# A change to a kernel

A Trainium2 kernel in raw Bass. Each change is traced through the code before it is run; then its result is given, and at the end why.

## The inputs

From the reference program:

~~~python
D_MODEL = 1024
BATCH = 1
SEQ = 512
DEPTH = 2
CTX_LEN = 256
GRID_W = 64
EPS = 1e-6
ROPE_BASE = 10000.0
Q_BLOCK = 128
f32 = jnp.float32
H_A = 4
DH_A = 64
DV_A = 2 * DH_A
A_W = H_A * DV_A
H_B = 4
DH_B = 128
B_W = H_B * DH_B
GDN_CHUNK = 64
CONV_K = 5
H_C = 8
DH_C = 128
WIN_R = 8
WIN_C = 16
MIX_ODD = H_C * DH_C
MIX_EVEN = A_W + B_W
EVEN_IN = 3 * A_W + 4 * B_W + 4 * H_B
EVEN_CUTS = [A_W, 2 * A_W, 3 * A_W, 3 * A_W + 3 * B_W, 3 * A_W + 4 * B_W]
FF_HIDDEN = ((8 * D_MODEL // 3 + 255) // 256) * 256
N_EVEN = (DEPTH + 1) // 2
N_ODD = DEPTH // 2
N_MIXERS = 3
PLE_DIM = 256
D_FF = 4 * D_MODEL
RMS_EPS = 1e-6
SC_WIDTH = 3
ATTN_HEAD_DIM = 128
ATTN_HEADS_PER_GROUP = D_MODEL // ATTN_HEAD_DIM
DILATED_PATTERNS = ((128, 1), (512, 4), (2048, 16))
N_ATTN_GROUPS = len(DILATED_PATTERNS)
ROPE_THETA = 500000.0
ROPE_DIM = ATTN_HEAD_DIM // 4
D_RNN = 1280
N_LRU_BLOCKS = 10
LRU_BLOCK = D_RNN // N_LRU_BLOCKS
LRU_CONV_WIDTH = 4
LRU_C = 8.0
_drawn_inputs = setup_inputs
def setup_inputs(seed=0):
    out = dict(first_inputs(seed))
    for name, value in second_inputs(seed + 1).items():
        if name != "x":
            out[name + "_2"] = value
    return out
def setup_inputs(seed=0):
    import zlib
    import numpy as np
    out = dict(_drawn_inputs(seed))
    spreads = {}
    factors = {'norm_mix': 7.424,
     'norm_ffn': 4.554,
     'diff_qk_gain': 8.0,
     'diff_lambda': 8.0,
     'diff_subln': 52.936,
     'gdn_norm': 8.0,
     'na_qk_gain': 8.0,
     'na_rpb': 64.0,
     'norm_ple_2': 200.0,
     'norm_mix_2': 7.492,
     'norm_mlp_2': 33.485,
     'p_2': 8.0,
     'attn_w_qkv_2': 3.185,
     'attn_w_o_2': 3.198,
     'ple_w_gate_2': 8.0,
     'ple_w_proj_2': 8.0}
    for name, (base, spread) in spreads.items():
        noise = np.random.default_rng([zlib.crc32(name.encode()), seed]).standard_normal(out[name].shape)
        drawn = base * np.exp(spread * noise) if base else spread * noise
        out[name] = __import__('jax').numpy.asarray(drawn.astype(out[name].dtype))
    for name, factor in factors.items():
        out[name] = (out[name] * factor).astype(out[name].dtype)
    return out
~~~

## The kernel

This version passes the check below. Parts that the changes do not touch are left out, as marked.

~~~python
from contextlib import ExitStack
import numpy as np
import concourse.bass as bass
from concourse import mybir
P = 128
D = 1024
KD = D // P
LAT, CTX = 512, 256
T = LAT + CTX
NT = T // P
HD = 128
FF = 2816
# ... lines 13 to 16 left out
H_EVEN, H_ODD = 4, 8
# ... lines 18 to 20 left out
LEVELS = 7
LAST = LEVELS - 1
R_CY, R_X, R_Y = 3 * (LAST - 1) + 2, 2 + 3 * (LAST - 2) + 2, 2 + 3 * (LAST - 1)
# ... lines 24 to 38 left out
def shape_constants():
# ... lines 40 to 69 left out
    for b in range(LAST):
# ... lines 71 to 74 left out
    c["levels"] = np.stack(lev, 1).reshape(P, LAST * 2 * P)
# ... lines 76 to 87 left out
CONST_PARTS = [("ident", P), ("ones", P), ("sel32", 34), ("half", P), ("rotA", P), ("upto", 2 * P),
               ("near", GRID), ("dil", 2 * P), ("cosA", LAT), ("sinA", LAT),
               ("levels", LAST * 2 * P), ("invp", 1)]
# ... lines 91 to 97 left out
MOD_FIRST, MOD_STEPS = 16, 5
# ... lines 99 to 128 left out
def views(nc, ctx):
    def sb(name, width):
        return ctx.enter_context(nc.sbuf_tensor(name, [P, width], F32))
    m = {}
    x, h, o = sb("resid", KD * T), sb("hid_in", KD * T), sb("mixed", KD * T)
# ... lines 134 to 137 left out
    small = sb("small", SMALL)
    psl = ctx.enter_context(nc.psum_tensor("ps_lin", [P, 2, 1024], F32))
    psc = ctx.enter_context(nc.psum_tensor("ps_c", [P, 1024], F32))
    psd = ctx.enter_context(nc.psum_tensor("ps_d", [P, 1024], F32))
    def cut(t, at, *dims):
        n = int(np.prod(dims))
        v = t[:, at:at + n]
        if len(dims) == 2:
            v = v.rearrange("p (a b) -> p a b", a=dims[0])
        if len(dims) == 3:
            v = v.rearrange("p (a b c) -> p a b c", a=dims[0], b=dims[1])
        return v
# ... lines 150 to 157 left out
    m["levels"] = cut(const, CONST_AT["levels"][0], LAST, 2, P).bitcast(mybir.dt.uint32)
# ... lines 159 to 161 left out
    m["psl"], m["psc"], m["psd"] = psl, psc, psd
    at = [0]
    def sm(name, *dims):
        m[name] = cut(small, at[0], *dims)
        at[0] += int(np.prod(dims))
    sm("eps", 1); sm("epsl", 1); sm("SC", KD, 32); sm("MOD", 2 * 48, 2); sm("MA", 8, KD)
    sm("dgain", 1); sm("lam", 4); sm("e_la", NT, 8); sm("e_beta", NT, 8); sm("e_g", NT, 8)
    sm("nalog", 8); sm("gt", NT, 16); sm("Z", 4); sm("MX", 4); sm("RZ", 4); sm("NM", 4)
    sm("cw", CONV); sm("RC", NRES)
    assert at[0] <= SMALL - 72, at[0]
    m["W0"] = cut(big, 5120, 4, KD * LAT)
    m["TURN0"], m["ROWS0"] = cut(o, 0, 2, LAT), cut(o, 2 * LAT, 16, 4, 2)
    m["WX"] = cut(x, 0, KD, LAT)
    m["AT"] = [cut(x, KD * LAT, LAT)] + [cut(x, KD * LAT + i * LAT, LAT) for i in (2, 3)]
    m["DG"] = cut(x, KD * LAT + LAT, 4, P)
    m["F"] = cut(big, 0, 8, T)
    m["V"] = cut(big, 8 * T, NT, 512)
    m["FB"] = cut(big, 9216, 16, T)
    m["WG"], m["GR"] = cut(big, 21504, KD, 32), cut(big, 21760, T)
    m["QN"], m["KN"] = cut(o, 4 * T, T), cut(o, 5 * T, T)
    m["VH"] = cut(o, 6 * T, NT, P)
    m["ROT"], m["ROWS"] = cut(o, 7 * T, LAT), cut(o, 7 * T + LAT, 4 * MOD_STEPS, 4, 2)
    m["PR"] = [m["SQ"][:, 0, :], m["SQ"][:, 1, :], m["RS"][:, 0, :], m["RS"][:, 1, :]]
    m["CX"], m["CY"] = cut(big, 0, T), cut(big, 4 * T, T)
    m["PT"], m["PTC"] = cut(big, 21504, NT, LAT), cut(big, 21504 + NT * LAT, 2, CTX)
    m["gL"], m["gX"], m["gY"] = (cut(h, i * 1536, 12, P) for i in range(3))
    m["gq"], m["gk"], m["gv"] = ([cut(t, i * T, T) for t in (x, big)] for i in range(3))
    m["kt"], m["gS"] = cut(big, 2304, NT, P), cut(big, 3072, 12, P)
    m["aqk"], m["nwT"], m["bv"] = (cut(big, 4608 + i * 1536, 12, P) for i in range(3))
# ... lines 191 to 197 stand in the diff
    gaps = [cut(t, 0, KD, T)[:, 4 * i:4 * i + 4, LAT:T] for t in (h, x) for i in range(2)]
    def weight_places(places):
        return [{n: cut(t, at + u, 4, w) for n, u, w in (("11+22", 0, P), ("sum", 512, 2 * P), ("21-11", 1536, P),
                                                         ("12-22", 2048, P))} for t, at in places]
    up_sums = [cut(big, 16896 + 1536 * i, 4, T // 2) for i in range(5)]
    up_weights = weight_places([(o, 0), (o, 2560)])
    up_parts = [cut(big, 24576 + 384 * i, T // 2) for i in range(2)] + [cut(o, 5120 + 384 * i, T // 2) for i in range(2)]
    mlp = (gaps + [cut(big, 24576, 4, LAT // 2)], weight_places([(big, 16384), (big, 18944)]),
           [cut(big, 21504 + 256 * i, LAT // 2) for i in range(4)])
    ple = ([cut(big, 1024 * i, 4, LAT // 2) for i in range(5)],) + mlp[1:]
    m["PJ"], m["RSP"] = cut(big, 5120, KD, LAT), cut(big, 23552, LAT)
    m["STR"] = {"up0": (up_sums, up_weights, up_parts),
                "up1": ([v[:, :, 0:LAT // 2] for v in up_sums], up_weights, [v[:, 0:LAT // 2] for v in up_parts]),
                "mup0": mlp, "mup1": mlp, "ple0": ple, "ple1": ple,
                "sc_in": (mlp[0], weight_places([(big, 4096), (big, 6656)]), mlp[2]),
                "dil": (mlp[0], mlp[1], mlp[2])}
    m["PROD"] = [psc[:, LAT:1024], psl[:, 1, LAT:1024], psl[:, 0, 0:LAT], psl[:, 0, LAT:1024], psl[:, 1, 0:LAT],
                 psd[:, LAT:1024], psd[:, 0:LAT]]
    m["PRODQ"] = [psl[:, 1, 0:256], psl[:, 0, 768:1024], psl[:, 0, 0:256], psl[:, 0, 256:512], psl[:, 0, 512:768],
                  psd[:, 512:768], psl[:, 1, 512:768]]
    m["TMP"], m["GT"] = cut(big, 22528, 2, LAT), cut(big, 23552, 2, LAT)
    def pair_sums(hid, width, place):
        hw, v = width // 2, []
        for p in range(hid.shape[1] // 2):
            t, at = place(p)
            b12, b21 = hid[:, 2 * p, hw:width], hid[:, 2 * p + 1, 0:hw]
            v.append([b12, b21] + [t[:, at + i * hw:at + (i + 1) * hw] for i in range(3)])
        return v
    m["DOWN"] = {}
    for name, width in (("down0", T), ("down1", LAT)):
        m["DOWN"][name] = (m["HID"], width, m["STR"]["up" + name[-1]],
                           pair_sums(m["HID"], width, lambda p: (h, 1152 * p) if p < 5 else (big, 16896 + 1152 * (p - 5))))
    for name in ("mdown0", "mdown1"):
        m["DOWN"][name] = (m["HIDM"], LAT, mlp,
                           pair_sums(m["HIDM"], LAT, lambda p: (o, 768 * p) if p < 8 else (h, 768 * (p - 8))))
    m["WV"], m["WV1"] = cut(ring, 0, KD, LAT), cut(big, 0, KD, 2 * P)
    m["FQ"], m["FK"], m["VO"] = cut(big, 0, 2, LAT), cut(big, 1024, 2, T), cut(big, 10240, NT, D)
    m["BM"] = cut(big, 16384, H_ODD, 14, GRID)
    m["NQN"] = [cut(big, 23552, LAT), cut(big, 2560, LAT)]
    m["NKN"] = [cut(big, 24064, T), cut(big, 3072, T)]
    m["SB"], m["NPT"] = cut(big, 3840, 4, T), cut(big, 6912, NT, LAT)
    m["FS"], m["CT"], m["RS2"] = cut(big, 0, 6, LAT), cut(big, 3072, 2, LAT), cut(big, 9216, LAT)
    m["DQ"], m["DR"] = cut(big, 22528, 2, LAT), cut(big, 3072, 6, LAT)
    m["DV"], m["WV0"] = cut(big, 6144, 3, LAT), cut(big, 0, KD, P)
    m["DPT"] = cut(big, 7680, NT, P)
    m["DSB"] = cut(big, 8448, 4, T)
    m["DC"], m["DS"], m["DT"] = cut(big, 11520, LAT), cut(big, 12032, LAT), cut(big, 12544, 4, LAT)
    m["band"] = cut(big, 14592, (2 * NRES - 1) * P)
    return m
BIG = 25600
SMALL = 880
RBW = 3784
AFTER = {"ffn0": "even_out", "ffn1": "odd_out", "mlp2": "sc_out", "mlp3": "dil_out"}
AFTER_PLE = {"mix3": 0, "final": 1}
H_COUNT = {n: KD * (i + 1) for i, n in enumerate(NORMS)}
SUMS = KD - 2
GATE_PIECES = KD + 2
MM_COUNT = {n: KD + i for i, n in enumerate(NORMS)}
ACC_COUNT = {n: SUMS * i for i, n in enumerate(NORMS)}
LATE = ("mix2", "mlp2", "ple2", "mix3", "mlp3", "ple3")
SC_ORDER = [c for k in range(KD) for c in (KD + k, 2 * KD + k, k)]
TILES = [[4, 5, 0, 1, 2, 3], [5, 4, 3, 2, 1, 0]]
TWO_PI = [6.28125, 0.0019354820251464844, -1.7484556025237907e-07]
class Sems:
    def __init__(self, nc, ctx):
        self.nc, self.ctx, self.made = nc, ctx, {}
    def __getattr__(self, name):
        if name not in self.made:
            self.made[name] = self.ctx.enter_context(self.nc.semaphore(name))
        return self.made[name]
class Chain:
    def __init__(self, eng, sem):
        self.eng, self.sem, self.n, self.steps = eng, sem, 0, 0
    def __call__(self, ins):
        ins.then_inc(self.sem, 1)
        self.n = self.n + 1
        self.steps += 1
        self.eng.wait_ge(self.sem, self.n)
# ... lines 276 to 284 left out
def network(nc, a):
    with ExitStack() as ctx:
        m = views(nc, ctx)
        s = Sems(nc, ctx)
        X, H, O, psl, psc, psd = (m[k] for k in ("X", "H", "O", "psl", "psc", "psd"))
# ... lines 290 to 292 left out
        SIDE = whole(psd)
# ... lines 294 to 297 left out
        SUMS0 = [whole(psc), whole(psd)]
# ... lines 299 to 309 left out
        def _(sp):
            def load(dst, src, sem):
                sp.dma_start(dst, src).then_inc(sem, 16)
# ... lines 313 to 370 left out
            def mod_fill(n):
                if n == MOD_STEPS * H_EVEN:
# ... lines 373 to 383 left out
            for h in range(H_EVEN):
                n = MOD_STEPS * h
                mod_fill(n + 1)
                if h + 1 < H_EVEN:
                    sp.wait_ge(buf_full[1], BUFS["even_b"] + 2 * h + 1)
                    fill_cols(ew, 0, EVEN_B + (h + 1) * 512)
                for j in range(2, MOD_STEPS + 1):
                    mod_fill(n + j)
                if h + 1 < H_EVEN:
                    sp.wait_ge(buf_full[0], BUFS["even_b"] + 2 * h + 2)
                    fill_cols(ew, 1, EVEN_B + (h + 1) * 512 + 256)
            def reload_x():
                sp.wait_ge(s.o_new, 2 * H_EVEN - 1)
                sp.wait_ge(s.r_l, 2 * H_EVEN)
                sp.wait_ge(s.r_kq_out, 2 * H_EVEN)
                sp.wait_ge(s.r_ops, OPS_STEPS * (H_EVEN - 1) + 3)
# ... lines 400 to 543 left out
        def _(pe):
# ... lines 545 to 575 left out
            def cols_phase(name, iters, width, src=H, norm_of=None, conv=False, ahead=0):
                f, b = FILLS[name], BUFS[name]
                def two(i, first):
                    for sl in range(2):
                        pe.wait_ge(ring_full[sl], 32 * (f + i + 1))
                        for n in range(2):
# ... lines 582 to 585 left out
                            product(n, b + 2 * i + sl, [(WC[sl][:, k, n * P:(n + 1) * P], src[:, k, :])
# ... lines 587 to 591 left out
            def down_phase(name, over=True):
                st, base, ev, groups = DOWN[name]
                src, width, (_, weights, _), sums = m["DOWN"][name]
# ... lines 595 to 601 left out
                for q in range(4 * G):
# ... lines 603 to 627 left out
                    four(5, ws["sum"][:, :, 0:P], lambda p: src[:, 2 * p + 1, hw:width])
                    four(2, ws["sum"][:, :, P:2 * P], lambda p: src[:, 2 * p, 0:hw])
# ... lines 630 to 736 left out
            def gather(rows):
                n = 2 * rows.shape[1]
                for a in range(4):
                    last = mm(psd[32 * a:32 * a + 32, 0:n].rearrange("p (c r) -> p c r", r=2), m["sel32"][:, 0:32],
# ... lines 741 to 749 left out
            pe.wait_ge(s.mod_turn, 4)
# ... lines 751 to 766 left out
            for u, v in parts(T):
                for k in range(KD):
                    j = k % 4
                    last = mm(psd[32 * j:32 * j + 32, u:v], m["WG"][:, k, :], H[:, k, u:v], start=(k < 4), stop=(k >= 4))
            last.then_inc(s.g_raw, 1)
            def gates():
                pe.wait_ge(s.g_act, 1)
                for t in range(NT):
                    last = mm(psd[:, t * 16:(t + 1) * 16], m["GR"][:, t * P:(t + 1) * P], m["sel32"][:, 0:16], start=True, stop=True)
# ... lines 776 to 778 left out
            pe.wait_ge(s.g_ready, 4)
            for d in range(2):
                last = mm(psd[:, 512 + d * 24:512 + d * 24 + 24].rearrange("p (t h) -> p t h", t=NT),
                          m["upto"][:, d, :], m["e_la"][:, :, 4 * d:4 * d + 4], start=True, stop=True)
# ... lines 783 to 785 left out
            pe.wait_ge(s.g_ready, 6)
# ... lines 787 to 792 left out
            def mod_slot(h, j):
                if j == MOD_STEPS:
                    pe.wait_ge(s.mod_new, h)
                    pe.wait_ge(s.mod_turn, 4 + MOD_STEPS * (h + 1))
                    gather(m["ROWS"])
                else:
                    pe.wait_ge(s.mod_out, 4 + MOD_STEPS * h + j)
                    pe.wait_ge(s.mod_full, 16 * (MOD_STEPS * h + j + 1))
                    modulate(psd[:, LAT:2 * LAT], m["WX"])
            with pe.Fori(0, H_EVEN) as h:
# ... lines 803 to 863 left out
            pe.wait_ge(s.mod_new, H_EVEN)
# ... lines 865 to 871 left out
            def delta_decay(n, d, places):
                pe.wait_ge(s.r_rb, 2 * n + d + 1)
                over_tokens(places, m["gD"][:, d * NT:(d + 1) * NT, :].rearrange("p a b -> p (a b)"))\
# ... lines 875 to 881 left out
            def delta_head(h):
                gq, gk, gv, qg = (m[k][h % 2] for k in ("gq", "gk", "gv", "qg"))
                n = h + 1 if h + 1 < H_EVEN else None
# ... lines 885 to 907 left out
                for t in range(NT):
                    c = slice(t * P, (t + 1) * P)
                    last = mm(psd[:, c], gk[:, c], gq[:, c], start=True, stop=True)
                last.then_inc(s.r_kq, 1)
# ... lines 912 to 936 left out
                def last_products(d):
                    lo, up = CORNER[d]
                    c = 3 * (LAST - 1) + d
                    pe.wait_ge(s.r_y, R_Y * h + 2 + 3 * (LAST - 1) - 1 + d)
# ... lines 941 to 946 left out
                def last_updates(d):
                    lo, up = CORNER[d]
                    c = 3 * (LAST - 1) + d
# ... lines 950 to 957 left out
                for e in range(1, LEVELS):
                    if e == LAST:
# ... lines 960 to 968 left out
                    if n is not None and e == 2:
                        pe.wait_ge(s.r_kq_out, 2 * h + 2)
# ... lines 971 to 989 left out
                for i in range(NT):
# ... lines 991 to 1002 left out
                    for d in range(2):
# ... lines 1004 to 1009 left out
                        mm(psl[:, d, 512:512 + P], m["gu"][:, d, :], m["aqk"][:, j, :], start=(i == 0), stop=True)\
# ... lines 1011 to 1017 left out
            for h in range(H_EVEN):
                delta_head(h)
            pe.wait_ge(s.r_u_out, 12 * H_EVEN)
            pe.wait_ge(s.r_state, 12 * H_EVEN)
            pe.wait_ge(s.r_o, 12 * H_EVEN)
            pe.wait_ge(s.o_new, 2 * H_EVEN - 1)
            begun("even_out", 0, 0, 2, T)
            delta_out_sums(H_EVEN - 1, whole(psc))
            begun("even_out", 0, 2, KD - 1, T)
            pe.wait_ge(s.o_new, 2 * H_EVEN)
# ... lines 1028 to 1040 left out
            def raw_k(h, k0, k1):
                for k in range(k0, k1):
                    for u, v in parts(T):
                        last = mm(psd[:, u:v], WC[h % 2][:, k, P:2 * P], H[:, k, u:v], start=(k == 0), stop=(k == KD - 1))
                if k1 == KD:
                    last.then_inc(s.a_lin, 1)
            def late_values(h, t0, t1):
# ... lines 1048 to 1052 left out
                for t in range(t0, t1):
                    last = steps(psd[:, t * P:(t + 1) * P],
# ... lines 1055 to 1098 left out
            for h in range(H_ODD):
# ... lines 1100 to 1103 left out
                if h + 1 < H_ODD:
                    pe.wait_ge(s.a_raw, 2 * h + 4)
                    mean_square(h + 1, 0, psd)
                turn(g)
                scores(g + 3)
                if h + 1 < H_ODD:
                    pe.wait_ge(s.a_ln, 2 * h + 3)
                    mean_square(h + 1, 1, psd)
                if h + 2 < H_ODD:
                    raw_q(h + 2, psd[:, LAT:2 * LAT])
# ... lines 1114 to 1165 left out
            def dil_scores(h, i):
                ps = [psc, psd][i % 2]
# ... lines 1168 to 1184 left out
            def dil_values(h, i):
# ... lines 1186 to 1188 left out
                steps(psd[:, i * P:(i + 1) * P], [(v, DPT[:, bl, :]) for bl, v in enumerate(vals)])\
# ... lines 1190 to 1194 left out
            def dil_head(h, before):
                def slot(g):
# ... lines 1197 to 1246 left out
                    if first:
                        pe.wait_ge(s.l_rs, 1)
                        for t in range(NRES):
                            last = mm(psd[:, t:t + 1], m["RSP"][:, t * P:(t + 1) * P], ident[:, 0:1], start=True, stop=True)
# ... lines 1251 to 1289 left out
        def tiles(v):
            return v.rearrange("p (t c) -> p t c", c=P)
        def half(v, d):
            return v[:, d * NT:(d + 1) * NT, :]
# ... lines 1294 to 1301 left out
        def _(act):
            fn = act.activation
            chain = Chain(act, s.act_step)
            def copies(name, iters, dst, width):
                b = BUFS[name]
                with act.Fori(0, iters) as i:
                    for sl in range(2):
                        act.wait_ge(buf_full[0], b + 2 * i + sl + 1)
                        fn(flat(dst)[:, ds((4 * i + 2 * sl) * width, width)], psl[:, 0, 0:width], ACT.Copy)\
# ... lines 1311 to 1313 left out
            def rstd(todo, scale, ready, sem):
                for dst, src, count in todo:
                    act.wait_ge(ready, count)
                    chain(fn(dst, src, ACT.Ln, bias=m["eps"], scale=scale))
                for dst, src, count in todo:
                    fn(dst, dst, ACT.Exp, scale=-0.5).then_inc(sem, 1)
# ... lines 1320 to 1379 left out
            fn(m["GR"], psd[:, 0:T], ACT.Copy).then_inc(s.g_act, 1)
# ... lines 1381 to 1384 left out
            act.wait_ge(s.g_ready, 3)
            fn(m["e_beta"], m["gt"][:, :, 0:8], ACT.Sigmoid).then_inc(s.g_act, 1)
            logs()
            chain(fn(m["e_la"], m["e_la"], ACT.Exp))
            fn(m["e_la"], m["e_la"], ACT.Ln, bias=1.0).then_inc(s.g_act, 1)
            fn(m["nalog"], m["rows"][:, 256:264], ACT.Exp).then_inc(s.g_act, 1)
            act.wait_ge(s.g_ready, 2)
# ... lines 1392 to 1399 left out
            def mod_rows(h, j):
                act.wait_ge(s.mod_mm, 4 + MOD_STEPS * h + j + 1)
                act.wait_ge(s.mod_turn, 4 + MOD_STEPS * h + max(j - 2, 0))
                fn(m["AT"][j % 3], psd[:, LAT:2 * LAT], ACT.Copy).then_inc(s.mod_out, 1)
            def diff_head(h):
# ... lines 1405 to 1420 left out
                for i in range(NT):
# ... lines 1422 to 1426 left out
                    if i < 4:
                        fn(PT[:, :, i * P:(i + 1) * P], tiles(psc[:, 0:T]), ACT.Copy).then_inc(s.d_pt, 1)
                    else:
                        fn(m["PTC"][:, :, (i - 4) * P:(i - 3) * P], tiles(psc[:, LAT:T]), ACT.Copy)\
# ... lines 1431 to 1439 left out
            chain.loop(H_EVEN, 3, diff_head)
            gS, gD = m["gS"], m["gD"]
            def gate_of(h):
                act.wait_ge(s.r_kq, h + 1)
                act.wait_ge(s.r_sq, 2 * h + 2)
                fn(m["gk"][h % 2], flat(m["FB"])[:, (12 + h) * T:(13 + h) * T], ACT.Silu).then_inc(s.r_gate, 1)
            def silu(n, j):
# ... lines 1447 to 1449 left out
                if n and j:
                    act.wait_ge(s.o_new, H_EVEN + n - 1)
                fn(m[("gq", "gk", "gv")[j]][n % 2], flat(m["FB"])[:, (4 * j + n) * T:(4 * j + n + 1) * T], ACT.Silu)\
                    .then_inc(s.r_conv if j == 2 else s.r_silu, 1)
            def log_of(n, j, places):
                act.wait_ge(s.r_ss, 2 * n + j + 1)
                if n and j == 0:
                    act.wait_ge(s.o_new, H_EVEN + n - 1)
# ... lines 1458 to 1466 left out
            def exp_gate(n):
                act.wait_ge(s.r_gh, n + 1)
                fn(m["eg"][n % 2], m["gh"][n % 2], ACT.Exp).then_inc(s.r_eg, 1)
# ... lines 1470 to 1474 left out
            def exp_decay(n, d):
                act.wait_ge(s.r_diff, 2 * n + d + 1)
                fn(gD[:, d * NT:(d + 1) * NT, :], gD[:, d * NT:(d + 1) * NT, :], ACT.Exp).then_inc(s.r_decay, 1)
            def out_squares(h):
                act.wait_ge(s.r_o, 12 * (h + 1))
                if h + 1 < H_EVEN:
                    act.wait_ge(s.r_ss, 2 * h + 3)
                fn(SQ[:, 0, :], m["gv"][h % 2], ACT.Square).then_inc(s.r_osq, 1)
            def out_log(h, places):
                act.wait_ge(s.r_oms, h + 1)
                act.wait_ge(s.r_norm, 2 * min(h + 2, H_EVEN))
# ... lines 1486 to 1491 left out
            def delta_head(h):
                n = h + 1 if h + 1 < H_EVEN else None
                if h:
                    out_squares(h - 1)
                    logs()
                act.wait_ge(s.r_vt, h + 1)
                fn(half(m["bv"], 1), tiles(psl[:, 0, 0:T]), ACT.Copy).then_inc(s.r_vt_out, 1)
                if h:
                    out_log(h - 1, SIDE)
                act.wait_ge(s.r_kt, h + 1)
                fn(m["kt"], tiles(psl[:, 1, 0:T]), ACT.Copy).then_inc(s.r_kt_out, 1)
                if h:
                    out_rstd(h - 1)
                for e in range(1, LEVELS):
                    for g in range(3 if e < LAST else 2):
                        c = 3 * (e - 1) + g
                        act.wait_ge(s.r_cy, R_CY * h + c + 1)
                        if e < LAST:
                            fn(four(gS, g), tiles(CYB[c % 2]), ACT.Copy).then_inc(s.r_cy_out, 1)
                        else:
                            lo, up = CORNER[g]
                            fn(half(gS, g)[up, :, lo], corners(CYB[c % 2][up, :]), ACT.Copy).then_inc(s.r_cy_out, 1)
                    if e == LAST:
                        for d in range(2):
                            lo, up = CORNER[d]
# ... lines 1517 to 1533 stand in the diff
                            rstd_of_head(n)
                            exp_gate(n)
                        if e == 5:
                            exp_rows(n, 0, SIDE)
                            exp_decay(n, 0)
                        if e == 6:
                            exp_rows(n, 1, SIDE)
                for d in range(2):
                    act.wait_ge(s.r_w, 2 * h + d + 1)
                    fn(half(m["nwT"], d), tiles(psl[:, d, 0:T]), ACT.Copy).then_inc(s.r_w_out, 1)
                if n is not None:
                    exp_decay(n, 1)
                for i in range(NT):
                    for d in range(2):
# ... lines 1548 to 1554 stand in the diff
            act.wait_ge(s.r_silu, 2)
            for j, g in enumerate(["gq", "gk"]):
                fn(SQ[:, j, :], m[g][0], ACT.Square).then_inc(s.r_sq, 1)
            logs()
            for j in range(2):
                log_of(0, j, SUMS0[j])
            rstd_of_head(0)
            for d in range(2):
                exp_rows(0, d, DECAY0[d])
            for d in range(2):
                exp_decay(0, d)
            for h in range(H_EVEN):
                delta_head(h)
            out_squares(H_EVEN - 1)
            logs()
            out_log(H_EVEN - 1, whole(psc))
            out_rstd(H_EVEN - 1)
            def strassen(name, width, then=None, loop=True):
                _, base, ev, half = STRASSEN[name]
                hw = width // 2
                m3, m4 = (m["PROD"][j][:, 0:hw] for j in (2, 3))
                c3, c4 = m["STR"][name][2][0:2]
                def slot(i, sl):
                    n, e = base + 2 * i + sl, ev + 2 * i + sl
# ... lines 1579 to 1611 left out
            def raw(h, j, ps):
# ... lines 1613 to 1615 left out
                dst = (m["FQ"], m["FK"])[j][:, h % 2, :]
                fn(dst, ps, ACT.Copy).then_inc(s.a_raw, 1)
# ... lines 1618 to 1635 left out
            def turned(g):
                act.wait_ge(s.a_turn, g + 1)
                fn(m["NPT"][:, :, g % 4 * P:(g % 4 + 1) * P], tiles(psc[:, 0:T]), ACT.Copy).then_inc(s.a_pt, 1)
            def late_values(h):
                act.wait_ge(s.a_lin, 2 * h + 6)
                fn(m["VO"][:, :, h * P:(h + 1) * P], tiles(psd[:, 0:T]), ACT.Copy).then_inc(s.a_raw, 1)
# ... lines 1642 to 1646 left out
            raw(0, 1, psd[:, 0:T])
# ... lines 1648 to 1653 left out
            raw(1, 1, psd[:, 0:T])
            square(1, 1)
            exps(1)
            for h in range(H_ODD):
# ... lines 1658 to 1661 left out
                if h + 1 < H_ODD:
                    rstd_of(h + 1, 1, psd[:, 0:T])
                turned(g)
                exps(g + 3)
                if h + 1 < H_ODD:
                    rstd_of(h + 1, 0, psd[:, 0:LAT])
                if h + 2 < H_ODD:
                    raw(h + 2, 0, psd[:, LAT:2 * LAT])
# ... lines 1670 to 1676 left out
                if h + 2 < H_ODD:
                    raw(h + 2, 1, psd[:, 0:T])
# ... lines 1679 to 1686 left out
            def mlp(l):
# ... lines 1688 to 1701 left out
                def dil_input(k):
                    act.wait_ge(s.x_ple, k + 1)
                    fn(tiles(H[:, k, 0:LAT]), by_residue(X[:, k, 0:LAT]), ACT.Identity,
# ... lines 1705 to 1738 left out
            def turned(h, i):
# ... lines 1740 to 1742 left out
                fn(m["DPT"], tiles(psc[:, 0:T]), ACT.Copy).then_inc(s.l_pt, 1)
            def output(h):
                act.wait_ge(s.l_pv, 4 * h + 4)
                fn(by_residue(flat(O)[:, ds(h * T, LAT)]),
                   psd[:, 0:LAT].rearrange("p (r q) -> p r q", r=NRES), ACT.Copy).then_inc(s.l_o, 1)
# ... lines 1748 to 1781 left out
        def _(dve):
# ... lines 1783 to 1786 left out
            def copies(name, iters, dst, width):
                b = BUFS[name]
                with dve.Fori(0, iters) as i:
                    for sl in range(2):
                        dve.wait_ge(buf_full[1], b + 2 * i + sl + 1)
                        dve.tensor_copy(flat(dst)[:, ds((4 * i + 2 * sl + 1) * width, width)],
# ... lines 1793 to 1839 left out
            def hidden_sums(name, pairs):
                src, width, _, sums = m["DOWN"][name]
                hw = width // 2
                for p, n in sum_order(name, pairs):
                    b11, b12 = src[:, 2 * p, 0:hw], src[:, 2 * p, hw:width]
                    b21, b22 = src[:, 2 * p + 1, 0:hw], src[:, 2 * p + 1, hw:width]
# ... lines 1846 to 1983 left out
            def mod_scale(l, w):
                for q in range(2):
                    chain(stt(m["MA"][:, 4 * l + 2 * w + q, :], MOD[:, l * 48 + 24 * w + 8:l * 48 + 24 * w + 16, q],
                              1.0, m["v_" + ["norm_mix", "norm_ffn"][w]][:, l * KD:(l + 1) * KD], add, mul))
            def first_rows(v):
                return v.rearrange("p (k a i) -> p k a i", a=4, i=32)[:, :, :, 0:2]
            for n in range(4):
                dve.wait_ge(s.mod_mm, n + 1)
                if n >= 2:
                    dve.wait_ge(s.mod_turn, n - 1)
                dve.transpose(m["TURN0"][:, n % 2, :], psl[:, n % 2, 0:LAT]).then_inc(s.mod_out, 1)
                dve.wait_ge(s.mod_out, n + 1)
                dve.tensor_copy(m["ROWS0"][:, 4 * n:4 * n + 4, :, :], first_rows(m["TURN0"][:, n % 2, :]))\
                    .then_inc(s.mod_turn, 1)
            dve.wait_ge(s.mod_sum, 1)
            chain(tt(MOD[:, 0:MOD_FIRST, :], psd[:, 0:2 * MOD_FIRST].rearrange("p (a b) -> p a b", b=2),
                     mod_bias(0, MOD_FIRST), add))
            mod_scale(0, 0)
            norm("mix0", T, modulated(0, 0))
            dve.wait_ge(s.rows_in, 16)
            lt = m["lamt"]
            for j in range(2):
                chain(tt(lt, m["rows"][:, 128 * j:128 * j + 64], m["rows"][:, 128 * j + 64:128 * j + 128], mul))
                dve.reduce_sum(m["lam"][:, j:j + 1], lt, AX).then_inc(s.g_ready, 1)
                dve.wait_ge(s.g_ready, j + 1)
            copies("even_qk", 2, m["F"], T)
            dve.wait_ge(s.g_raw, 2)
            chain(dve.tensor_copy(m["gt"], psd[:, 0:96].rearrange("p (t g) -> p t g", t=NT)))
            dt = m["rows"][:, 264:272].unsqueeze(1).to_broadcast([P, NT, 8])
            chain(tt(m["e_g"], m["gt"][:, :, 8:16], dt, add))
            chain(ts(m["e_la"], m["e_g"], -1.0, None, mul))
            tt(m["e_la"], m["e_la"], m["e_g"], ALU.min).then_inc(s.g_ready, 1)
            dve.wait_ge(s.g_act, 5)
            chain(stt(m["e_g"], m["e_g"], 0.0, m["e_la"], ALU.max, add))
            stt(m["e_la"], m["e_g"], -1.0, m["nalog"].unsqueeze(1).to_broadcast([P, NT, 8]), mul, mul)\
                .then_inc(s.g_ready, 1)
            chain(tt(m["lam"][:, 2:3], m["lam"][:, 1:2], m["lam"][:, 0:1], sub))
            chain(ts(m["lam"][:, 2:3], m["lam"][:, 2:3], LAM_INIT, None, sub))
            chain(ts(m["dgain"], m["v_subln"], 1.0 - LAM_INIT, None, mul))
            for t in (1, 3, 5):
                dve.wait_ge(buf_full[1], BUFS["even_v"] + t // 2 + 1)
                dve.tensor_copy(m["V"][:, t, :], psl[:, 1, 0:LAT]).then_inc(buf_free[1], 1)
            dve.wait_ge(s.g_raw, 3)
            for d in range(2):
# ... lines 2028 to 2033 stand in the diff
            bb = BUFS["even_b"]
            def later(h, sl):
                dve.wait_ge(buf_full[1], bb + 2 * h + sl + 1)
                dve.tensor_copy(flat(m["FB"])[:, ds((4 * h + 2 * sl + 1) * T, T)], psl[:, 1, 0:T])\
                    .then_inc(buf_free[1], 1)
            def turn_rows(h, j):
                dve.wait_ge(s.mod_out, 4 + MOD_STEPS * h + j + 1)
                dve.wait_ge(s.mod_turn, 4 + MOD_STEPS * h + j)
                chain(dve.transpose(m["ROT"], m["AT"][j % 3]))
                dve.tensor_copy(m["ROWS"][:, 4 * j:4 * j + 4, :, :], first_rows(m["ROT"])).then_inc(s.mod_turn, 1)
            def diff_head(h):
                for j, q in enumerate(["QN", "KN"]):
                    dve.wait_ge(s.d_rs, 2 * h + j + 1)
                    stt(m[q], flat(m["F"])[:, ds((4 * j + h) * T, T)], m["v_diff_gain"][:, j:j + 1],
                        RS[:, j, :], mul, mul).then_inc(s.d_norm, 1)
                for j, (q, ps) in enumerate([("QN", psc[:, 0:LAT]), ("KN", psc[:, LAT:2 * LAT])]):
                    dve.wait_ge(s.d_rot, 2 * h + j + 1)
                    if j:
                        dve.wait_ge(s.d_qk, 2 * h + 1)
                    chain(tt(m["ROT"], ps[:, 0:LAT], m["sinA"], mul))
                    chain(tt(m[q][:, 0:LAT], m[q][:, 0:LAT], m["cosA"], mul))
                    tt(m[q][:, 0:LAT], m[q][:, 0:LAT], m["ROT"], add).then_inc(s.d_qk, 1)
                later(h, 0)
                dve.wait_ge(s.d_qk, 2 * h + 2)
# ... lines 2058 to 2061 left out
                        z = 2 * (i % 2) + mp
                        dve.wait_ge(s.d_s, 12 * h + 2 * i + mp + 1)
                        chain(dve.reduce_max(MX[:, z:z + 1], psl[:, mp, u0:T], AX))
                        ts(NM[:, z:z + 1], MX[:, z:z + 1], -0.125, None, mul).then_inc(s.d_max, 1)
                def scales(i):
                    z = 2 * (i % 2)
                    dve.wait_ge(s.d_exp, 12 * h + 2 * i + 2)
                    softmax_scale(i, z, 2)
                    ts(m["DG"][:, z, :], ident, RZ[:, z:z + 1], None, mul)
                    ts(m["DG"][:, z + 1, :], ident, RZ[:, z + 1:z + 2], m["lam"][:, 2:3], mul, mul)\
                        .then_inc(s.d_p, 1)
                maxes(0)
                for i in range(NT):
                    scales(i)
                    if i + 1 < NT:
                        maxes(i + 1)
                for j in (1, 2, 3):
                    turn_rows(h, j)
                dve.wait_ge(s.d_ors, h + 1)
                stt(flat(O)[:, ds(h * T, T)], psl[:, 0, 0:T], m["dgain"], RS[:, 0, :], mul, mul).then_inc(s.o_new, 1)
                later(h, 1)
                turn_rows(h, 4)
                dve.wait_ge(s.mod_sum, 1 + h + 1)
                c, n = MOD_FIRST + 4 * MOD_STEPS * h, 4 * MOD_STEPS
# ... lines 2086 to 2103 stand in the diff
            def normalise(n, j):
                g = (m["gq"], m["gk"])[j][n % 2]
                dve.wait_ge(s.r_rs, 2 * n + j + 1)
                stt(g, g, HD ** -0.5 if j == 0 else 1.0, RS[:, j, :], mul, mul).then_inc(s.r_norm, 1)
            def differences(n, d, places):
                dve.wait_ge(s.r_gh, n + 1)
                dve.wait_ge(s.r_grow, 2 * n + d + 1)
                for ps, u, v in places:
                    c = slice(d * NT + u // P, d * NT + v // P)
                    chain(tt(gD[:, c, :], tiles(ps), over_cols(m["gh"][n % 2][:, c], (v - u) // P), sub))
                stt(half(gD, d), half(gD, d), -1.0, half(gD, d), mul, ALU.min).then_inc(s.r_diff, 1)
            def head_out(h):
                gv = m["gv"][h % 2]
                dve.wait_ge(s.r_ors, h + 1)
                chain(stt(gv, gv, m["v_gdn_norm"], RS[:, 0, :], mul, mul))
                dve.wait_ge(s.r_gate, h + 1)
                tt(flat(O)[:, (4 + h) * T:(5 + h) * T], gv, m["gk"][h % 2], mul).then_inc(s.o_new, 1)
            def by_pair(v):
                return v.rearrange("p (a b) c -> p a b c", a=2)
            def level(e, g):
                rows = m["levels"][:, e, :, :] if g == 1 else m["levels"][:, e, g // 2:g // 2 + 1, :]
                return rows.unsqueeze(2).to_broadcast([P, 2, 2, P])
            def delta_head(h):
                n = h + 1 if h + 1 < H_EVEN else None
                bh, gv = m["bh"][h % 2], m["gv"][h % 2]
                for d in range(2):
                    dve.wait_ge(s.r_kk, h + 1)
                    dve.wait_ge(s.r_decay, 2 * h + d + 1)
# ... lines 2132 to 2146 stand in the diff
                    if 1 < e < LAST:
                        for g in range(3):
                            dve.wait_ge(s.r_y, R_Y * h + 2 + 3 * (e - 2) + g + 1)
                            dve.transpose(four(m["gX"], g), four(m["gY"], g)).then_inc(s.r_x, 1)
                    for g in range(3 if e < LAST else 0):
                        c = 3 * (e - 1) + g
# ... lines 2153 to 2159 stand in the diff
                            dve.transpose(half(m["gX"], d)[b, :, a], half(m["gY"], d)[a, :, b]).then_inc(s.r_x, 1)
                    if e == 1 and h:
                        head_out(h - 1)
                    if e == 2:
                        for d in range(2):
                            dve.wait_ge(s.r_kq_out, 2 * h + d + 1)
                            tt(half(m["aqk"], d), half(m["aqk"], d), over_tiles(m["upto"][:, d, :]), mul)\
                                .then_inc(s.r_aqk, 1)
                        if n is not None:
                            gates_of(n)
                    if n is not None:
                        if e == 5:
                            beta_gate(n)
                            normalise(n, 0)
                        if e == 6:
                            normalise(n, 1)
                seen = set()
                for i in range(NT):
                    c = 12 * h + 2 * i
                    for d in range(2):
                        t = TILES[d][i]
                        dve.wait_ge(s.r_kv, c + d + 1)
                        kv, st = psl[:, d, 0:P], m["gst"][:, d, :]
                        if i == 0:
                            dve.tensor_copy(st, kv).then_inc(s.r_state, 1)
                        else:
                            if d == 0:
                                dve.wait_ge(s.r_ops, OPS_STEPS * h + 6)
                                dve.wait_ge(s.r_state, c)
                            stt(st, st, m["gl"][h % 2][:, d * NT + t:d * NT + t + 1], kv, mul, add)\
                                .then_inc(s.r_state, 1)
                    for d in range(2):
                        t = TILES[d][i]
                        dve.wait_ge(s.r_oT, c + d + 1)
                        o, src = gv[:, t * P:(t + 1) * P], psl[:, d, 512:512 + P]
                        if t in seen:
                            dve.wait_ge(s.r_o, c + d)
                            tt(o, o, src, add).then_inc(s.r_o, 1)
# ... lines 2198 to 2204 stand in the diff
                tt(half(gD, d), over_tiles(m["upto"][:, d, :]), over_cols(m["lah"][0][:, d * NT:(d + 1) * NT]),
# ... lines 2206 to 2211 stand in the diff
            for h in range(H_EVEN):
                delta_head(h)
            head_out(H_EVEN - 1)
            def swiglu(l, width):
                _, _, ev, _ = STRASSEN[f"up{l}"]
                def post(i, sl):
                    dve.wait_ge(s.u_silu, KF * l + 2 * i + sl + 1)
                    dve.wait_ge(s.u_out, 2 * (ev + 2 * i + sl) + 2)
                    tt(flat(m["HID"])[:, ds((2 * i + sl) * T, width)], SQ[:, sl, 0:width], RS[:, sl, 0:width], mul)\
                        .then_inc(s.up_new, 1)
                strassen(f"up{l}", width, lambda i, sl: (SQ[:, sl, 0:width], RS[:, sl, 0:width]), post,
                         f"down{l}")
            dve.wait_ge(s.x_in, 64)
            residual("even_out", T, 16)
            norm("ffn0", T, modulated(0, 1), "up0")
            swiglu(0, T)
            down("down0", gated(40))
            norm("mix1", T, modulated(1, 0))
            for r in range(2):
                for t in (1, 3, 5):
                    dve.wait_ge(buf_full[1], BUFS["odd_v"] + 3 * r + t // 2 + 1)
                    w = LAT if r == 0 else 2 * P
                    dve.tensor_copy(m["VO"][:, t, r * LAT:r * LAT + w], psl[:, 1, 0:w]).then_inc(buf_free[1], 1)
            dve.wait_ge(s.rb_in, 16 * H_ODD)
# ... lines 2236 to 2411 left out
            dve.tensor_copy(tiles(m["RSP"]), by_residue(RS[:, 0, 0:LAT])).then_inc(s.l_rs, 1)
# ... lines 2413 to 2421 left out
            def dil_head(h, first=False):
                def slot(g):
# ... lines 2424 to 2443 left out
                    for n in range(2):
# ... lines 2445 to 2447 left out
                        else:
                            v = tiles(m["DV"][:, n + 1, :])
# ... lines 2450 to 2457 left out
                def maxes(i):
                    ps = [psc, psd][i % 2]
# ... lines 2460 to 2470 left out
                for g in range(4):
                    slot(g)
                    if first and g == 0:
                        dve.wait_ge(s.l_rs, 2)
                        dve.tensor_copy(m["RC"], psd[:, 0:NRES]).then_inc(s.l_rs, 1)
# ... lines 2476 to 2478 left out
                tt(tiles(m["DV"][:, 0, 256:LAT]), tiles(psl[:, 1, 256:LAT]), over_cols(m["RC"][:, 2:4], 2), mul)\
# ... lines 2480 to 2490 left out
        def _(pool):
# ... lines 2492 to 2537 left out
            chain.loop(H_EVEN, 4 * 14, round_, first=1)
# ... lines 2539 to 2555 left out
            def decay_rows(n, h):
                pool.wait_ge(s.r_gh, n + 1)
                pool.wait_ge(s.r_l, 2 * n)
                pool.wait_ge(s.r_kq_out, 2 * n)
                pool.wait_ge(s.r_ops, OPS_STEPS * h + 3)
                for d in range(2):
                    c = slice(d * NT, (d + 1) * NT)
                    tt(half(gD, d), over_tiles(m["upto"][:, d, :]), over_cols(m["lah"][n % 2][:, c]), mul)\
                        .then_inc(s.r_rb, 1)
            gD = m["gD"]
            for h in range(H_EVEN):
                n = h + 1 if h + 1 < H_EVEN else None
                qg, gl, bh = m["qg"][h % 2], m["gl"][h % 2], m["bh"][h % 2]
# ... lines 2569 to 2571 left out
                tt(half(m["bv"], 0), half(m["bv"], 1), over_cols(bh[:, 0:NT]), mul).then_inc(s.r_ops, 1)
# ... lines 2573 to 2576 left out
                for d in range(2):
                    end = P - 1 if d == 0 else 0
                    tt(half(m["kg"], d), m["kt"], half(gD, d)[:, :, end:end + 1].to_broadcast([P, NT, P]), mul)\
# ... lines 2580 to 2593 left out
                for d in range(2):
                    tt(half(qg, d), half(qg, d), tiles(m["gq"][h % 2]), mul).then_inc(s.r_ops, 1)
                pool.wait_ge(s.r_ops, OPS_STEPS * h + 1)
                tt(half(m["bv"], 1), half(m["bv"], 1), over_cols(bh[:, NT:2 * NT]), mul).then_inc(s.r_ops, 1)
                if n is not None:
                    eye(n)
            def hidden_sums(name):
                st, base, _, groups = DOWN[name]
                src, width, _, sums = m["DOWN"][name]
                hw, ready = width // 2, s.up_new if st < 2 else s.hid_new
                for p, n in sum_order(name, [p for p in range(len(sums)) if p not in HERE[name]]):
# ... lines 2605 to 2608 left out
                    b11, b12 = src[:, 2 * p, 0:hw], src[:, 2 * p, hw:width]
                    b21, b22 = src[:, 2 * p + 1, 0:hw], src[:, 2 * p + 1, hw:width]
# ... lines 2611 to 2688 left out
~~~

## The check

Each version is built for the chip and then run in the instruction-level simulator with its race detector on. The run must end, and the outputs must be finite and agree with the reference within bounds. A version can fail by a data race, a semaphore race, a deadlock, NaN or inf, wrong values, a read of memory that it has not written, or a refusal by the build. The simulator fills memory that was never written with NaN and refuses most reads of bytes that still belong to an earlier tile.

## Change 1, to the kernel above

~~~diff
--- before.py
+++ after.py
@@ -191,7 +191,7 @@
     m["kg"], m["qg"] = cut(big, 21504, 12, P), [cut(x, 2304, 12, P), cut(big, 23040, 12, P)]
     m["gD"] = cut(x, 3840, 12, P)
     for i, name in enumerate(["gh", "bh", "eg", "nbx", "gl", "lah"]):
-        m[name] = [cut(x, 5376 + 12 * i, 12), cut(small, SMALL - 72 + 12 * i, 12)]
+        m[name] = [cut(small, SMALL - 72 + 12 * i, 12), cut(x, 5376 + 12 * i, 12)]
     m["gu"], m["gst"] = cut(big, 24576, 2, P), cut(big, 24832, 2, P)
     m["HID"], m["HIDM"] = cut(big, 0, KF, T), cut(big, 0, KM, LAT)
     m["PE2"], m["WP"] = cut(big, 24576, 2, LAT), [m["X"][:, 4 * k:4 * k + 4, LAT:T] for k in range(2)]
@@ -1517,17 +1517,16 @@
                             c = 3 * (LAST - 1) + d
                             act.wait_ge(s.r_ycy, R_CY * h + c + 1)
                             fn(half(m["gY"], d)[up, :, lo], corners(YCYB[c % 2][up, :]), ACT.Copy).then_inc(s.r_corner, 1)
-                    if e == 1:
-                        if n is not None:
+                    if e == 3:
+                        gate_of(h)
+                    if n is not None:
+                        if e == 1:
                             silu(n, 0)
-                        gate_of(h)
-                        if n is not None:
+                        if e == 2:
                             silu(n, 1)
-                    if n is not None:
-                        if e == 2:
                             silu(n, 2)
+                        if e == 3:
                             logs()
-                        if e == 3:
                             log_of(n, 0, SIDE)
                         if e == 4:
                             log_of(n, 1, SIDE)
@@ -1548,7 +1547,7 @@
                         act.wait_ge(s.r_u, 12 * h + 2 * i + d + 1)
                         fn(m["gu"][:, d, :], psc[:, d * 512:d * 512 + P], ACT.Copy).then_inc(s.r_u_out, 1)
             act.wait_ge(buf_free[1], BUFS["even_out"])
-            act.wait_ge(s.mod_new, H_EVEN)
+            act.wait_ge(s.mod_turn, 4 + MOD_STEPS * H_EVEN)
             exp_gate(0)
             for j in range(3):
                 silu(0, j)
@@ -2028,6 +2027,16 @@
                 dve.tensor_copy(m["e_g"][:, :, 4 * d:4 * d + 4],
                                 psd[:, 512 + 24 * d:536 + 24 * d].rearrange("p (t h) -> p t h", t=NT))\
                     .then_inc(s.g_ready, 1)
+            def gates_of(n):
+                for dst, src in ((m["gh"], m["e_g"]), (m["bh"], m["e_beta"]), (m["lah"], m["e_la"])):
+                    last = dve.tensor_copy(dst[n % 2].rearrange("p (d t o) -> p d t o", d=2, t=NT),
+                                           src.rearrange("p t (d h) -> p d t h", d=2)[:, :, :, n:n + 1])
+                    if dst is m["lah"]:
+                        last.then_inc(s.r_gh, 1)
+                    else:
+                        chain(last)
+            dve.wait_ge(s.g_ready, 6)
+            gates_of(0)
             dve.wait_ge(buf_free[0], BUFS["even_b"])
             def softmax_scale(i, z, n):
                 chain(dve.reciprocal(RZ[:, z:z + n], Z[:, z:z + n]))
@@ -2086,18 +2095,7 @@
                 tt(MOD[:, ds(c, n), :], psd[:, 0:2 * n].rearrange("p (a b) -> p a b", b=2), mod_bias(c, n), add)\
                     .then_inc(s.mod_new, 1)
             chain.loop(H_EVEN, 4 + 12 + 6 + MOD_STEPS, diff_head)
-            dve.wait_ge(s.mod_new, H_EVEN)
-            for l, w in ((0, 1), (1, 0), (1, 1)):
-                mod_scale(l, w)
             gD = m["gD"]
-            def gates_of(n):
-                for dst, src in ((m["gh"], m["e_g"]), (m["bh"], m["e_beta"]), (m["lah"], m["e_la"])):
-                    last = dve.tensor_copy(dst[n % 2].rearrange("p (d t o) -> p d t o", d=2, t=NT),
-                                           src.rearrange("p t (d h) -> p d t h", d=2)[:, :, :, n:n + 1])
-                    if dst is m["lah"]:
-                        last.then_inc(s.r_gh, 1)
-                    else:
-                        chain(last)
             def beta_gate(n):
                 dve.wait_ge(s.r_eg, n + 1)
                 stt(m["nbx"][n % 2], m["bh"][n % 2], -1.0, m["eg"][n % 2], mul, mul).then_inc(s.r_nbx, 1)
@@ -2132,15 +2130,15 @@
                     chain(tt(half(m["gL"], d), tiles(psc[:, 0:T]), half(gD, d), mul))
                     stt(half(m["gL"], d), half(m["gL"], d), -1.0, over_cols(bh[:, d * NT:(d + 1) * NT]), mul, mul)\
                         .then_inc(s.r_l, 1)
-                for d in range(2):
-                    dve.wait_ge(s.r_kq, h + 1)
-                    tt(half(m["aqk"], d), tiles(psd[:, 0:T]), half(gD, d), mul).then_inc(s.r_kq_out, 1)
                     dve.wait_ge(s.r_eye, 2 * h + d + 1)
                     dve.wait_ge(s.r_l, 2 * h + d + 1)
                     dve.copy_predicated(half(m["gX"], d), over_tiles(m["levels"][:, 0, 1 - d, :]), half(m["gL"], d))\
                         .then_inc(s.r_x, 1)
                     dve.wait_ge(s.r_x, R_X * h + d + 1)
                     dve.transpose(half(m["gY"], d), half(m["gX"], d)).then_inc(s.r_y, 1)
+                dve.wait_ge(s.r_kq, h + 1)
+                for d in range(2):
+                    tt(half(m["aqk"], d), tiles(psd[:, 0:T]), half(gD, d), mul).then_inc(s.r_kq_out, 1)
                 for e in range(1, LEVELS):
                     if n is not None and e >= 5:
                         differences(n, e - 5, SIDE)
@@ -2153,7 +2151,7 @@
                         dve.wait_ge(s.r_ycy, R_CY * h + c + 1)
                         dve.copy_predicated(by_pair(four(m["gY"], g)), level(e, g), by_pair(tiles(YCYB[c % 2])))\
                             .then_inc(s.r_y, 1)
-                    if e == LAST:
+                    if e == LAST - 1:
                         for d in range(2):
                             a, b = QUARTER[d]
                             dve.wait_ge(s.r_y, R_Y * h + 2 + 3 * (LAST - 1) - 1 + d)
@@ -2198,7 +2196,6 @@
                         else:
                             dve.tensor_copy(o, src).then_inc(s.r_o, 1)
                         seen.add(t)
-            gates_of(0)
             dve.wait_ge(s.r_gh, 1)
             dve.wait_ge(s.const_rest, 16)
             for d in range(2):
@@ -2206,6 +2203,9 @@
                    mul).then_inc(s.r_rb, 1)
             for d in range(2):
                 differences(0, d, DECAY0[d])
+            dve.wait_ge(s.mod_new, H_EVEN)
+            for l, w in ((0, 1), (1, 0), (1, 1)):
+                mod_scale(l, w)
             for j in range(2):
                 normalise(0, j)
             beta_gate(0)
~~~

### Trace

1. Hunks in order.
 - Views: swaps the two homes of `gh, bh, eg, nbx, gl, lah`. Index 0 is now in `small` 808..880, index 1 in `x` 5376..5448.
 - ACT levels: `gate_of(h)` moves from e=1 to e=3, `silu(n,1)` from e=1 to e=2, `logs()` from e=2 to e=3.
 - ACT entry: `mod_new >= H_EVEN` becomes `mod_turn >= 4 + MOD_STEPS * H_EVEN` (24).
 - DVE: `gates_of` and the call `gates_of(0)` move before `diff_head`, behind `g_ready >= 6`.
 - DVE after `diff_head`: the `mod_new` wait and three `mod_scale` calls leave this place.
 - DVE head start: `gX`/`gY` setup joins the `gL` loop, and the `aqk` products follow it.
 - DVE corner transposes move from e=6 to e=5.
 - DVE: the old `gates_of(0)` is removed, and the `mod_new` wait and `mod_scale` land after `differences(0, ...)`.

2. Early `gates_of(0)`. It reads `e_g`, `e_beta`, `e_la`. `e_g` gets its last copies from DVE itself, and `g_ready >= 6` waits for both. `e_beta` is ACT's Sigmoid, before its later `g_act` increments, and DVE has already done `dve.wait_ge(s.g_act, 5)`. `e_la` is written by DVE with a `g_ready` increment inside the count of 6 (2 lam, min, stt, 2 copies). The destination is `small` 808 upward; `assert at[0] <= SMALL - 72` keeps the named fields below it. In the old layout index 0 was `x` 5376, inside `AT[1]` (`KD*LAT + 2*LAT` = 5120..5632), so the early write needed another home for index 0, which the swap gives. The first use of the swap is sound.

3. Does the weaker ACT wait expose `x`? `silu(0, 0..2)` writes `x` 0..2304, over `WX` (0..4096), read by PE's `modulate`. `mod_turn` = 24 needs `turn_rows(3,4)`, which waits `mod_out` 24. ACT raises that only after the last `modulate` product is complete. ACT's `exp_gate(0)` writes `eg[0]`, now in `small`. The last `gather` reads `ROWS` in `o`, which these writes do not touch. PE itself has `pe.wait_ge(s.mod_new, H_EVEN)` at the delta entry before reusing `psd`. No conflict in the printed lines.

4. DVE without its early `mod_new` wait. It writes `gD` = `x` 3840..5376, over the end of `WX`, `AT[0]`, `DG` and the start of `AT[1]`. DVE has waited `mod_out` 24 and has itself consumed every `AT` by chained transposes; `d_ors` comes after the products that used `DG`. The moved `mod_scale` still stands behind `mod_new >= 4`, which DVE's own `diff_head` raises, so no deadlock.

5. ACT order. For h=0: `silu(1,0)` at e=1, `silu(1,1)` and `silu(1,2)` at e=2 waiting `o_new >= 4`, already met. For h=2, n=3: `o_new >= 6`, raised by `head_out(1)` at the end of DVE's e=1. DVE needs nothing of ACT later than its e=1 copies for that, so e=2 is reachable. `head_out(h)` waits `r_gate >= h+1`, one head later, so e=3 is early enough. `gate_of` is outside `if n is not None`, so h=3 also gets it. Silu precedes `logs()` at e=3.

6. Head start on DVE. Per d: `gL`, `r_l`, then `r_eye`, `copy_predicated`, transpose. The self-waits are `r_l >= 2h+d+1` and `r_x >= 16h+d+1`. `eye(n)` is issued by the pool at the end of head h, so it does not need the later `r_kq_out`. `r_kq` was waited with the same value in both trips, so one wait suffices. PE's reuse of `psd` at e=2 has `pe.wait_ge(s.r_kq_out, 2 * h + 2)`. One point is not visible: `r_y` now reaches 17h+1 before the second `gL` read of `psc`. Which counts PE waits for at level 1 is left out, so nothing is concluded from it.

7. Corner transposes at e=5. `r_y` per head: 2 at the start, 3 for each e=1..5, total 17 = `R_Y`. The waits ask 17h+16 and 17h+17. After the e=5 `g` loop all 17 have been issued by DVE itself, so both are met. The e=5 products that read `gX` lie before the `r_ycy` counts DVE has waited. `r_x` totals 2+12+2 = 16 = `R_X`, in unchanged order. This closes.

8. The other side of the swap: which heads use index 1? Heads 1 and 3. Head 3 is last, and its sets now sit in `x`: `gh` 5376, `bh` 5388, `eg` 5400, `nbx` 5412, `gl` 5424, `lah` 5436. Before, head 3 was in `small` and only heads 0 and 2 used `x`. Who else writes `x` during head 3?

9. `reload_x` on the SP queue waits for `o_new >= 2*H_EVEN - 1` = 7, `r_l >= 8`, `r_kq_out >= 8`, and `r_ops >= OPS_STEPS*3 + 3`.
 - `o_new` = 7 is 4 from `diff_head` plus `head_out(0..2)`; the last is issued in head 3 at e=1.
 - `r_l` and `r_kq_out` of 8 are met at head 3's start.
 - `r_ops` third step of head 3 is the second `kg` product, after one `bv` product.
 These cover `gv[0]` and `qg[0]` of head 2 and `gD` of head 3, which are among the residents of `x` under the old layout. None covers the end of head 3.

10. What reads `x` 5376..5448 after that? In head 3's scan, DVE runs `stt(st, st, m["gl"][h % 2][:, d * NT + t:...], kv, mul, add)` for i=1..5, with h%2 = 1, reading `x` 5424..5436. This comes after all levels, far past DVE's e=1. Pool's `over_cols(bh[:, NT:2 * NT])` is issued after `pool.wait_ge(s.r_ops, OPS_STEPS * h + 1)` and after the `qg` products, so beyond step 3 as well. No `reload_x` wait reaches `r_state` 48 or the end of `r_ops`.

11. Does the reload touch those bytes? The load lines themselves are left out. `X` is eight chunks of T=768 in `x`; 5376 = 7*768, so the bytes are chunk 7, tokens 0..71. `residual("even_out", T, 16)` needs the whole residual, after `dve.wait_ge(s.x_in, 64)`, and `x` held delta data until then, so chunk 7 must be reloaded. An extra wait ahead of that piece would have had no purpose in the old layout and is not printed. The DMA queue is independent of DVE, and the Trainium skill says engines synchronise only through semaphores, so nothing orders the DMA write with DVE's read of `gl[1]`.

12. Ranking. Steps 2 to 7 close, apart from the unseen `psc` point. The exposed accesses include the SP reload of `x` chunk 7 against `gl[1]` and `bh[1]` of head 3. The race detector should report it before corrupted decay factors reach the output as wrong values. Forecast: failure by a data race.

Verdict before the run: it fails with a data race (chance of passing: 8 in 100).

### Result

The version failed with a data race.

~~~text
RaceCondition: Single-core race (core 0)
WRITE(resid) without proper synchronization with prior op READ(resid) which is Pool instruction #251, but this WRITE is only synchronized with Pool instructions through #244. The current op is SDMA packets on HWDGE queue of SP (qSPDynamicHW) engines 0,1,2,3,4,5,6,7,8,9,10,11,12,13,14,15 (#63 on engine 0).
Prior Instruction I-16406 :  PL TensorTensor wait:S[r_ops]>=28 out=[dt.float32@arena_set+8448:[[25600, 128], [1, 768]]] in=[dt.float32@arena_set+8448:[[25600, 128], [1, 768]], dt.float32@resid_set+5394:[[6144, 128], [1, 6], [0, 128]]] op=AluOpType.mult  update:S[r_ops]++1
Current Instruction I-161 :  SP DMACopy wait:S[r_ops]>=30 out=[dt.float32@resid_set:[[6144, 128], [768, 8], [1, 512]]] in=[dt.float32@in_xT_set:[[512, 1024], [1, 1], [1, 512]]] queue=qSPDynamicHW mode=Copy oob_is_err=True cce_op=AluOpType.bypass single_packet=False ant_dge_precooked=False  update:S[x_in]+=16
~~~

## Trying a fix

Steps 8 to 11 found this fault. Pool's read at `resid` 5394 is 5388 + 6, the second half of `bh[1]`; its wait for 28 places it in head 3. SP's copy waits only for `r_ops` 30. The repair awaits `r_ops` 36 for Pool and `r_state` 48 for DVE's `gl[1]` reads.

~~~diff
--- before.py
+++ after.py
@@ -397,5 +397,6 @@
                 sp.wait_ge(s.r_l, 2 * H_EVEN)
                 sp.wait_ge(s.r_kq_out, 2 * H_EVEN)
-                sp.wait_ge(s.r_ops, OPS_STEPS * (H_EVEN - 1) + 3)
+                sp.wait_ge(s.r_ops, OPS_STEPS * H_EVEN)
+                sp.wait_ge(s.r_state, 12 * H_EVEN)
                 load_x()
             cols_phase("even_out", a["even_w_out"], 2, first_free=all_done("even_b"), then=reload_x)
~~~

`OPS_STEPS` is 9, since 28 is 9 * 3 + 1, so 36 counts the final `bv` product; 48 counts the last `gl` read. Both are final totals, so no later increment can race with them. The added risk is a deadlock, if head 3 needed a load queued behind `reload_x`; no printed line does, and PE asks for `r_state` 48 before `even_out`. Heads 0 to 2 ran past the unseen `psc` point. A pass is likely. Chance of passing: 88 in 100.

The patched version passed the check.

The run confirms that the longer `r_ops` wait and the added `r_state` wait together let the check pass without a deadlock; the patched version was not run on a chip. This cures the fault: SP now awaits the last readers of `bh[1]` and `gl[1]`. It gives up the overlap of the residual's reload with the rest of head 3 up to the last state update of its scan. Giving index 1 a home outside `x` would be another place to mend. No run left the `r_state` wait out with the longer `r_ops` wait in place, so its need rests on the code.

## Why change 1 failed

The rule comes from the message and the code: the reload's waits must cover every earlier reader of the bytes it overwrites. Before the change, heads 0 and 2 used the sets in `x` and head 3 used `small`, so the same waits were enough.

A chip could be harmed: per the Trainium skill, engines synchronise only through semaphores, so a late Pool read can take reloaded residual as a gate (not run).

The trace in hindsight. Steps 8 to 12 decided it. Recounted: 16 `r_x` and 17 `r_y` per head, `mod_turn` 24 and the offsets 5376 to 5436 all hold.

Step 11 inferred the load of chunk 7, and steps 9 to 11 the absence of further waits, from printed lines around a gap; the message confirms the load, and that nothing ordered the write after the reported Pool read. It names `bh[1]`, the lesser candidate in step 10. The `gl[1]` read in the scan lies beyond the same printed waits, but no message shows it; the patched version orders it too. The open `psc` point of step 6 is settled for the simulator: the patched version keeps that order and passes.

To carry over. When alternating buffers swap homes, find which parity the last iteration uses. Then check that the waits before the next overwrite of each home reach that iteration's last readers.
